# A change to a kernel

A Trainium2 kernel in raw Bass. Each change is traced through the code before it is run; then its result is given, and at the end why.

## The inputs

From the reference program:

~~~python
D_MODEL = 1024
BATCH = 1
SEQ = 256
DEPTH = 2
CHUNK = 64
N_BRANCH = 3
POOL_GROUPS = 4
POOL_GW = 128
POOL_W = POOL_GROUPS * POOL_GW
POOL_WINDOWS = (2, 4, 8, 16)
ML_HEADS = 4
ML_DH = 128
ML_W = ML_HEADS * ML_DH
CONV_W = 4
FOX_HEADS = 8
FOX_DH = 64
FOX_W = FOX_HEADS * FOX_DH
Q_BLOCK = 128
D_FF = 2816
N_EXPERTS = 8
TOP_K = 2
D_FF_EXPERT = 3584
MOE_BLOCK = 128
NORM_EPS = 1e-6
IN_SIZES = (POOL_W, ML_W, ML_W, ML_W, ML_W, ML_HEADS, ML_HEADS, FOX_W, FOX_W, FOX_W, FOX_HEADS, N_BRANCH * D_MODEL)
IN_W = sum(IN_SIZES)
N_DENSE = (DEPTH + 1) // 2
N_MOE = DEPTH // 2
DEPTH_2 = 1
HEAD_DIM = 64
RWKV_HEADS = 6
RWKV_W = RWKV_HEADS * HEAD_DIM
D_DECAY_LORA = 64
D_AAA_LORA = 64
D_GATE_LORA = 128
RWKV_SPLITS = (RWKV_W, RWKV_W, RWKV_W, D_DECAY_LORA, D_AAA_LORA, D_GATE_LORA)
RWKV_COLS = sum(RWKV_SPLITS)
GN_EPS = 64e-5
NSA_Q_HEADS = 6
NSA_KV_GROUPS = 2
NSA_Q_PER_KV = NSA_Q_HEADS // NSA_KV_GROUPS
NSA_W = NSA_Q_HEADS * HEAD_DIM
NSA_N_BRANCH = 3
CMP_LEN = 32
def setup_inputs(seed=0):
    out = dict(first_inputs(seed))
    for name, value in second_inputs(seed + 1).items():
        if name != "x":
            out[name + "_2"] = value
    return out
def setup_inputs(seed=0):
    import zlib
    import numpy as np
    out = dict(_drawn_inputs(seed))
    spreads = {}
    factors = {'ml_b_i': 64.0,
     'post_mix_norm_2': 3.577,
     'pre_ffn_norm_2': 3.566,
     'post_ffn_norm_2': 18.462,
     'rw_k_k_2': 27.071,
     'rw_k_a_2': 4.239,
     'rw_gn_w_2': 4.492,
     'rw_gn_b_2': 5.612,
     'cmp_pe_k_2': 64.0,
     'cmp_pe_v_2': 8.0,
     's5_lam_re_2': 64.0,
     's5_lam_im_2': 26.096,
     's5_log_dt_2': 27.136,
     's5_b_re_2': 37.088,
     's5_b_im_2': 36.808,
     's5_c_re_2': 35.6,
     's5_c_im_2': 36.2,
     'conv_b_2': 3.63,
     'ple_norm_2': 35.787}
    for name, (base, spread) in spreads.items():
        noise = np.random.default_rng([zlib.crc32(name.encode()), seed]).standard_normal(out[name].shape)
        drawn = base * np.exp(spread * noise) if base else spread * noise
        out[name] = __import__('jax').numpy.asarray(drawn.astype(out[name].dtype))
    for name, factor in factors.items():
        out[name] = (out[name] * factor).astype(out[name].dtype)
    return out
~~~

## The kernel

This version passes the check below. Parts that the changes do not touch are left out, as marked.

~~~python
from contextlib import ExitStack
import numpy as np
import concourse.bass as bass
from concourse import mybir
F32 = mybir.dt.float32
I32 = mybir.dt.int32
ALU = mybir.AluOpType
ACT = mybir.ActivationFunctionType
AX = mybir.AxisListType
P = 128
T = 256
TT = T // P
D = 1024
# ... lines 14 to 21 left out
FOX_HEADS, FOX_DH = 8, 64
# ... lines 23 to 25 left out
N_EXPERTS, D_FFE = 8, 3584
RW_HEADS, HD, RW_W = 6, 64, 384
# ... lines 28 to 38 left out
        self.sem, self.n = sem, 0
    def on(self, ins, by=1):
        ins.then_inc(self.sem, by)
        self.n += by
        return ins
# ... lines 44 to 46 left out
    def step(self, ins, signal=None):
# ... lines 48 to 52 left out
class Machine:
# ... lines 54 to 57 left out
        sem = lambda name: ctx.enter_context(nc.semaphore(name))
# ... lines 59 to 75 left out
        self.bank = [ctx.enter_context(nc.psum_tensor(f"bank{i}", [P, 512], F32)) for i in range(8)]
# ... lines 77 to 131 left out
    def mm(self, pe, out, lhsT, rhs, start, stop, signal=None, **kw):
        ins = pe.matmul(out, lhsT, rhs, start=start, stop=stop, **kw)
        if signal is not None:
            signal.on(ins)
        elif self.owed:
            ins.then_inc(self.slabs_used, self.owed)
            self.used += self.owed
            self.owed = 0
        return ins
    def settle(self, pe, signal):
        pe.wait_ge(signal.sem, signal.n)
        if self.owed:
            pe.sem_inc(self.slabs_used, self.owed)
            self.used += self.owed
            self.owed = 0
# ... lines 147 to 230 left out
    m.xT = m.sb("xT", [P, KD, T])
# ... lines 232 to 375 left out
def par(m, name, at=0, j=0, n=1):
    t, r = m.at[(name, at)]
    return m.param[:, t, r + j:r + j + n]
def rmsnorm(m, src, dst, name, l=0, tmp=None, add_to=None, tiles=KD, width=D, extra=None):
    nc = m.nc
    with ExitStack() as ctx:
# ... lines 382 to 384 left out
        with nc.Block() as block:
            @block.scalar
            def _(act):
                act.activation(sq[:], src, ACT.Square).then_inc(sq_ready.sem, 1)
                act.wait_ge(sum_ready.sem, 1)
                act.activation(rstd[:], m.bank[7][:, 0:T // 4], ACT.Sqrt, scale=1.0 / width, bias=m.eps[:, 0:1]).then_inc(root_ready.sem, 1)
# ... lines 391 to 466 left out
def first_projections(m, l, jobs, put, small_loads):
    nc = m.nc
    pairs = [(key, q, last) for key in jobs for q, last in ((0, False), (2, True))]
    with ExitStack() as ctx:
# ... lines 471 to 474 left out
        with nc.Block() as block:
# ... lines 476 to 498 left out
            def _(act):
                for h in range(0 if l else 2):
                    act.activation(m.hT[:, 4 * h:4 * h + 4, :], m.xT[:, 4 * h:4 * h + 4, :], ACT.Square).then_inc(sq_ready.sem, 1)
                act.wait_ge(sum_ready.sem, 1)
                act.activation(rstd[:], m.bank[7][:, 0:T // 4], ACT.Sqrt, scale=1.0 / D, bias=m.eps[:, 0:1]).then_inc(root_ready.sem, 1)
# ... lines 504 to 506 left out
            def _(v):
                k_ = Engine(v, vchain.sem)
                for k in range(0 if l else KD):
                    v.tensor_scalar(xg[:, k, :], m.xT[:, k, :], par(m, "mix_norm_g", l, k), None, ALU.mult).then_inc(xg_ready.sem, 1)
# ... lines 511 to 574 left out
        bank = m.bank[6 + i % 2]
# ... lines 576 to 603 left out
        bank = self.m.bank[6 + i % 2]
# ... lines 605 to 665 left out
def local_mixers(m, l, u, cs, dT, wgrp, wsm, y_pool, raw, qk, mv, mo, fq, gi, gf, ff):
    nc = m.nc
    with ExitStack() as ctx:
# ... lines 669 to 675 left out
        with nc.Block() as block:
# ... lines 677 to 709 left out
            def _(act):
# ... lines 711 to 717 left out
                act.activation(ex[0:4, 0, :], ab[0:4, 0, :], ACT.Exp, scale=-1.0).then_inc(exp_ready.sem, 1)
                act.activation(ex[0:8, 1, :], ab[0:8, 1, :], ACT.Exp, scale=-1.0).then_inc(exp_ready.sem, 1)
# ... lines 720 to 728 left out
                for i in range(2):
                    act.wait_ge(pair_ready.sem, i + 3)
                    act.activation(fq[:, 2 * i:2 * i + 2, :], m.bank[(7, 0)[i]][:].rearrange("p (c n) -> p c n", c=2), ACT.Copy,
                                   scale=FOX_DH ** -0.5)
            @block.vector
            def _(v):
# ... lines 735 to 784 left out
                for g in range(4):
                    v.tensor_scalar(y_pool[:, g, :], half(5 + g // 2, g % 2), par(m, "pool_scale", l, g), None, ALU.mult)
# ... lines 787 to 790 left out
def mlstm(m, l, ctx, qk, mv, mo, gi, gf, y_ml, fill):
# ... lines 792 to 805 left out
    with nc.Block() as block:
        @block.vector
        def _(v):
# ... lines 809 to 828 left out
            def norm(i):
# ... lines 830 to 832 left out
                k.step(v.scalar_tensor_tensor(out=h[:, b, :], in0=h[:, b, :], scalar=par(m, "ml_norm_g", l, i),
# ... lines 834 to 851 left out
        def _(act):
            def weights(i):
                b = i % 2
                act.wait_ge(e_ready.sem, i + 1)
                act.activation(floor[:, b, :], m.bank[0 + b][:, T:2 * T], ACT.Exp, scale=-1.0).then_inc(floor_ready.sem, 1)
# ... lines 857 to 863 left out
            for i in range(ML_HEADS):
# ... lines 865 to 869 left out
                act.activation(sq[:, b, :], h[:, b, :], ACT.Square).then_inc(sq_ready.sem, 1)
                fill.move(act)
                act.wait_ge(ms_ready.sem, i + 1)
                act.activation(rs[:, b, :], m.bank[b][:, 0:T], ACT.Sqrt, scale=1.0 / ML_DH,
# ... lines 874 to 920 left out
def attention(m, name, ctx, heads, put, fill=None, early=None):
    nc = m.nc
    n = len(heads)
    S = m.sb(f"S_{name}", [P, 2, 384], ctx=ctx)
# ... lines 925 to 928 left out
    sc_ready, vchain, s_ready, max_ready, x_ready, p_ready, pt_ready, pt_out, o_ready, o_out = m.signals(10)
# ... lines 930 to 934 left out
    with nc.Block() as block:
        @block.tensor
        def _(pe):
            def scores(i):
# ... lines 939 to 949 left out
                ins.then_inc(sc_ready.sem, 1)
# ... lines 951 to 976 left out
        def _(v):
            k = Engine(v, vchain.sem)
            def soften(i):
                b = i % 2
                v.wait_ge(sc_ready.sem, i + 1)
# ... lines 982 to 1034 left out
class Router:
# ... lines 1036 to 1043 left out
    def clear(self, g, k):
        k.step(g.memset(self.w, 0.0))
        k.step(g.memset(self.count, 0.0))
        k.step(g.memset(self.count[:, N_EXPERTS:N_EXPERTS + 1], 1.0))
# ... lines 1048 to 1067 left out
def merge(m, l, ctx, y_fox, gates, br, router):
# ... lines 1069 to 1071 left out
    added, sq_done, xg_done, sums_ready, part_out, tok_ready, root_ready, turned = m.signals(8)
    part_sums = m.sb(f"part_sums_{l}", [P, T], ctx=ctx) if router else None
    with m.nc.Block() as block:
        @block.tensor
        def _(pe):
            def sums(q):
# ... lines 1078 to 1081 left out
                for k in (2 * q, 2 * q + 1):
                    for c, w, x in ((k % 4, router.w[:, k, :], m.hT), ((k + 2) % 4, router.count, router.sq)):
                        end = k == KD - 1 and x is router.sq
                        m.mm(pe, m.bank[0][32 * c:32 * c + 32, 0:T], w, x[:, k, :], q == 0, q == 3, sums_ready if end else None,
# ... lines 1086 to 1090 left out
            for i in range(KD):
# ... lines 1092 to 1094 left out
                for k in range(4):
                    m.mm(pe, m.bank[i % 4][:, 0:T], w[:, k, i % 4 * P:(i % 4 + 1) * P], y_fox[:, k, :], k == 0, k == 3,
# ... lines 1097 to 1099 left out
            for q in range(4):
                w = m.slab(pe, (l, "out", q // 2))
                for h in range(2):
                    for k in range(KD):
# ... lines 1104 to 1106 left out
                        m.mm(pe, m.bank[4 + q][:, h * T:(h + 1) * T], w[:, k, c:c + P], merged[:, k, :], k == 0, k == KD - 1,
# ... lines 1108 to 1112 left out
            if not router:
                m.settle(pe, pair_ready)
            else:
                sums(3)
                pe.wait_ge(added.sem, 2)
# ... lines 1118 to 1120 left out
                for t in range(TT):
                    m.mm(pe, m.bank[1][:, 16 * t:16 * t + 9], part_sums[:, t * P:(t + 1) * P], router.fold[:, 0:9], True, True,
# ... lines 1123 to 1127 left out
        def _(act):
# ... lines 1129 to 1133 left out
            for q in range(4):
                act.wait_ge(added.sem, q + 1)
                act.activation(squares[:, 2 * q:2 * q + 2, :], m.xT[:, 2 * q:2 * q + 2, :], ACT.Square).then_inc(sq_done.sem, 1)
            if router:
                act.wait_ge(tok_ready.sem, 1)
                act.activation(router.r, m.bank[1][:, 0:32].rearrange("p (t n) -> p t n", t=TT)[:, :, N_EXPERTS], ACT.Sqrt,
                               scale=1.0 / D, bias=m.eps[:, 0:1]).then_inc(root_ready.sem, 1)
# ... lines 1141 to 1145 left out
        def _(v):
# ... lines 1147 to 1163 left out
            for q in range(4):
                v.wait_ge(pair_ready.sem, q + 1)
                ins = v.tensor_tensor(m.xT[:, 2 * q:2 * q + 2, :], m.xT[:, 2 * q:2 * q + 2, :],
                                      m.bank[4 + q][:].rearrange("p (c n) -> p c n", c=2), ALU.add)
                k.step(ins, added)
                for c in (2 * q, 2 * q + 1):
                    to = m.hT if router else m.kept
                    v.tensor_scalar(to[:, c, :], m.xT[:, c, :], par(m, "ffn_norm_g", l, c), None, ALU.mult)\
                        .then_inc(xg_done.sem, 1)
            if router:
# ... lines 1174 to 1177 left out
                for t in range(TT):
                    ins = v.scalar_tensor_tensor(out=router.lg[:, t, :], in0=m.bank[1][:, 16 * t:16 * t + N_EXPERTS],
# ... lines 1180 to 1182 left out
        def _(sp):
            if router:
                sp.dma_start(router.w[:, :, 0:N_EXPERTS], m.a["moe_w_router"][0].rearrange("(k p) e -> p k e", p=P))\
# ... lines 1186 to 1189 left out
def embed(m, pe, i, bank, signal=None):
    w = m.slab(pe, ("2", "ple"))
    for h in range(2):
        for k in range(PLE // P):
            m.mm(pe, m.bank[bank][:, h * T:(h + 1) * T], w[:, k, (2 * i + h) * P:(2 * i + h + 1) * P], m.ple_T[:, k, :],
                 k == 0, k == PLE // P - 1, signal if h == 1 and k == PLE // P - 1 else None)
def gated_ffn(m, name, norm, l, keys, act_tile, act_tile_v, tail, extra_bufs, post=None, extra=None):
# ... lines 1197 to 1200 left out
    with ExitStack() as ctx:
# ... lines 1202 to 1210 left out
        with nc.Block() as block:
            @block.tensor
            def _(pe):
                slab = lambda which, f: m.slab(pe, (keys[which], f // 4 * 512))
                def down(f):
                    pe.wait_ge(act_ready.sem, f + 1)
                    w = slab(2, f)
                    for c in range(KD):
                        signal = down_done if c == KD - 1 else tail_ready if f == nf - 1 and c % 2 else None
                        m.mm(pe, m.bank[4 + c // 2][:, (c % 2) * T:(c % 2 + 1) * T], w[:, f % 4, c * P:(c + 1) * P],
# ... lines 1221 to 1226 left out
                for f in range(nf):
# ... lines 1228 to 1231 left out
                    for h in range(2):
                        w = slab(h, f)
                        for k in range(KD):
                            if post and f == 0 and h == 0:
                                pe.wait_ge(xg_ready.sem, k + 1)
                            m.mm(pe, m.bank[f % 4][:, h * T:(h + 1) * T], w[:, k, (f % 4) * P:(f % 4 + 1) * P],
# ... lines 1238 to 1259 left out
                if post:
                    pe.wait_ge(p_in.sem, 1)
                    embed(m, pe, 0, 2)
                    for q in range(4):
                        pe.wait_ge(last_sq.sem, q + 1)
                        for c in (2 * q, 2 * q + 1):
                            for j in range(4):
                                m.mm(pe, m.bank[0][32 * j:32 * j + 32, 0:T // 4], m.ones[:, 0:32], xg[:, c, 64 * j:64 * j + 64],
# ... lines 1268 to 1274 left out
                m.settle(pe, down_done)
            @block.scalar
            def _(act_e):
                k = Engine(act_e, achain.sem)
                root = lambda n: act_e.activation(rstd[:], m.bank[7][:, 0:T // 4], ACT.Sqrt, scale=1.0 / D,
# ... lines 1280 to 1282 left out
                for c in range(KD if post else 0):
                    act_e.wait_ge(x_ready.sem, c // 2 + 1)
                    act_e.activation(xg[:, c, :], m.xT[:, c, :], ACT.Copy, scale=par(m, norm, l, c)).then_inc(xg_ready.sem, 1)
                    act_e.activation(m.hT[:, c, :], m.xT[:, c, :], ACT.Square).then_inc(sq_ready.sem, 1)
# ... lines 1287 to 1292 left out
                for q in range(0 if post else 4):
                    act_e.wait_ge(h_out.sem, q + 1)
                    act_e.activation(m.hT[:, 2 * q:2 * q + 2, :], m.xT[:, 2 * q:2 * q + 2, :], ACT.Square)
                if post:
# ... lines 1297 to 1299 left out
                    for q in range(4):
                        act_e.wait_ge(h_out.sem, q + 1)
                        last_sq.on(act_e.activation(xg[:, 2 * q:2 * q + 2, :], m.hT[:, 2 * q:2 * q + 2, :], ACT.Square))
                    act_e.wait_ge(last_sums.sem, 1)
                    last_root.on(act_e.activation(rstd[:], m.bank[0][:, 0:T // 4], ACT.Sqrt, scale=1.0 / D, bias=m.eps[:, 0:1]))
            @block.vector
            def _(v):
# ... lines 1307 to 1314 left out
                if post:
                    for c in range(0, KD, 2):
                        two, x = raw[:, 0, :].rearrange("p (a n) -> p a n", a=2), m.xT[:, c:c + 2, :]
# ... lines 1318 to 1336 left out
                for q in range(4):
# ... lines 1338 to 1344 left out
                    else:
                        k.step(ins, h_out)
                        for c in (2 * q, 2 * q + 1):
                            v.tensor_scalar(xg[:, c, :], m.xT[:, c, :], par(m, "mix_norm_g", 1, c), None, ALU.mult)
# ... lines 1349 to 1358 left out
def dense_ffn(m):
# ... lines 1360 to 1369 left out
    def tail(v, q, ps):
        return v.tensor_tensor(m.xT[:, 2 * q:2 * q + 2, :], m.xT[:, 2 * q:2 * q + 2, :], ps, ALU.add)
    gated_ffn(m, "ffn", "ffn_norm_g", 0, ("ffg", "ffu", "ffd"), silu, times_up, tail, [])
def conv_ffn(m):
    m.ahead = 10 ** 6
    nf = D_FF // P
    def tap(j, f):
        r = j * 2 * nf + f
        return par(m, "conv_w_2", 0, r) if r < P else par(m, "conv_w_2", P, r - P)
    def bias(f):
        return par(m, "conv_b_2", 0, f) if f < nf else par(m, "conv_b_2", nf, f - nf)
# ... lines 1381 to 1405 left out
LAST = N_EXPERTS - 1
NO_ROW = LAST * CAP
def waves(e):
    return WAVES if e < N_EXPERTS - 1 else (WAVES[0], (16, 11))
def plan_experts(m):
    a = m.a
    for e in range(N_EXPERTS):
# ... lines 1413 to 1421 left out
class Experts:
    def __init__(self, m, ctx):
# ... lines 1424 to 1447 left out
        self.spread = sb("spread", [P, 2, N_EXPERTS + 1, T])
        self.steps = sb("steps", [1, 3 * N_STEPS + 1], I32)
        self.sel = sb("sel", [P, TT, CAP])
        self.selT = sb("selT", [P, GRP, T])
# ... lines 1452 to 1455 left out
        self.ye = sb("ye", [P, GRP, T])
        self.stepf = sb("steps_f", [1, 3 * N_STEPS + 1])
        self.ids = sb("ids", [1, 2, N_EXPERTS])
        self.active, self.rank = sb("active", [1, N_EXPERTS]), sb("rank", [1, N_EXPERTS])
        self.eq = sb("eq", [1, N_EXTRA, N_EXPERTS])
        self.job = sb("job", [1, N_EXTRA])
class Prepared:
# ... lines 1463 to 1536 left out
    def vector(self, v, part):
# ... lines 1538 to 1541 left out
        if part == 0:
            v.tensor_copy(LR, par(m, "s5_lam_re_2", 0, 0, NT))
            k.step(v.tensor_copy(LI, par(m, "s5_lam_im_2", 0, 0, NT)))
# ... lines 1545 to 1591 left out
class Routes:
    def __init__(self, m, x, ctx):
# ... lines 1594 to 1598 left out
        self.diag = x.selT[:, 0:TT, 0:P]
    def start(self):
        self.vchain, self.gchain, self.consts, self.mask_ready, self.pos_ready, self.e_ready, self.top_ready, self.h_out, \
            self.first_sel, self.diag_ready, self.rb_ready, self.rb_out = self.m.signals(12)
# ... lines 1603 to 1609 stand in the diff
    w_in, some_ready, pair_ready, sig_ready, hid_ready, down_done, step_added, steps_ready = m.signals(8)
    index_ready, token_ready, pchain = m.signals(3)
    picked, brought = (Signal(x) for x in m.fetch)
    written, zero_ready, zero_in, pairs_ready, weighed = m.signals(5)
# ... lines 1614 to 1621 left out
    with nc.Block() as block:
        @block.tensor
        def _(pe):
            def locate(e):
                pe.wait_ge(token_ready.sem, 1)
                pe.wait_ge(sel_ready.sem, e)
                for t in range(TT):
                    m.mm(pe, m.bank[4][:, 0:CAP], x.token[:, t, :], x.sel[:, t, :], t == 0, t == TT - 1,
                         gath if t == TT - 1 else None)
            def gather(e):
                for g in range(GRP):
                    for t in range(TT):
                        for cg in range(4):
                            end = g == GRP - 1 and t == TT - 1 and cg == 3
                            m.mm(pe, m.bank[4 + g // 2][32 * cg:32 * cg + 32, (g % 2) * T:(g % 2 + 1) * T],
                                 x.sel[:, t, 32 * g:32 * g + 32], x.h_tok[:, t, cg * T:(cg + 1) * T], t == 0 and g % 2 == 0,
                                 t == TT - 1, gath if end else None, skip_group_check=True)
            def expand(key, e, w, banks, ready, q0=0, q1=KD // 2):
                nb = waves(e)[w][1]
                for q in range(q0, q1):
                    s = m.slab(pe, (key, e, w, q))
                    for kk in range(2):
                        k = 2 * q + kk
                        for g in range(GRP):
                            for cg in range(4):
                                end = k == KD - 1 and g == GRP - 1 and cg == 3
                                m.mm(pe, banks[g][32 * cg:32 * cg + 32, 0:32 * nb], x.he[:, e % 2, g, k, :],
                                     chunk(s[:, kk, :], cg, nb), k == 0, k == KD - 1, ready if end else None,
                                     skip_group_check=True)
                    m.done_with_slab()
            def contract(e, w):
                nb = waves(e)[w][1]
                for b in range(nb):
                    s = m.slab(pe, ("ed", e, w, b // 4))
                    for g in range(GRP):
                        for cg in range(4):
                            first, last = w == 0 and b == 0, w == 1 and b == nb - 1
                            end = last and g == GRP - 1 and cg == 3
                            m.mm(pe, DN[g // 2][32 * cg:32 * cg + 32, (g % 2) * T:(g % 2 + 1) * T], x.actT[w][:, g, b, :],
                                 s[:, b % 4, cg * T:(cg + 1) * T], first and g % 2 == 0, last, d_done if end else None,
# ... lines 1662 to 1664 left out
            def bring():
                pe.wait_ge(weighed.sem, 2)
                for t in range(TT):
                    for c in range(KD):
                        ins = pe.transpose(SC[c // 2][:, c % 2 * T + t * P:c % 2 * T + (t + 1) * P],
# ... lines 1670 to 1676 stand in the diff
                    for g in range(GRP):
# ... lines 1678 to 1684 stand in the diff
                    e = (n % 2) * 4 + j
                    m.mm(pe, DN[j // 2][:, (j % 2) * T:(j % 2 + 1) * T], m.onehot[0:8, e, :], x.rowT[:, n // 2, :], True, True,
                         sp_ready if j == 3 else None)
            pe.wait_ge(rt.consts.sem, 1)
# ... lines 1689 to 1700 left out
            for i, src in enumerate((x.pos, x.g)):
                for t in range(TT):
                    c = i * T + t * P
                    m.mm(pe, m.bank[6][0:8, c:c + P], src[:, t, :], m.ident[:], True, True,
                         rows_ready if i == 1 and t == 1 else None)
            for t in range(TT):
                m.mm(pe, m.bank[7][:, t * P:(t + 1) * P], m.ones[:], rt.diag[:, t, :], True, True, rt.rb_ready if t else None)
            for e in range(N_EXPERTS):
# ... lines 1709 to 1737 left out
                if e + 1 < N_EXPERTS:
                    locate(e + 1)
                if e == LAST:
# ... lines 1741 to 1748 stand in the diff
                    for k in range(KD):
                        ins = pe.matmul(m.bank[b][:, 0:T], w[:, k, :], m.hT[:, k, :], start=k == 0, stop=k == KD - 1)
                ins.then_inc(pair_ready.sem, 1)
                pe.wait_ge(hid_ready.sem, i + 1)
                for q in range(KD):
# ... lines 1754 to 1759 stand in the diff
                act.wait_ge(sp_ready.sem, n + 1)
                for j in range(2):
                    ins = act.activation(x.spread[:, n // 2, (n % 2) * 4 + 2 * j:(n % 2) * 4 + 2 * j + 2, :],
                                         DN[j][:].rearrange("p (e n) -> p e n", e=2), ACT.Copy)
                ins.then_inc(sp_out.sem, 1)
            for q in range(4):
                part = x.h_tok[:, q // 2, :].rearrange("p (c b r) -> p b c r", c=4, r=32)[:, q % 2 * 4:q % 2 * 4 + 4]
                act.activation(part, m.bank[2 + q][:].rearrange("p (b c r) -> p b c r", c=4, r=32), ACT.Copy,
                               scale=router.r[:, q // 2:q // 2 + 1]).then_inc(rt.h_out.sem, 1)
# ... lines 1769 to 1776 left out
            for e in range(N_EXPERTS):
                if e:
                    act.wait_ge(d_done.sem, e)
                    if e >= 2:
                        act.wait_ge(written.sem, 64 * (e - 1))
                    act.activation(x.ye[:, 0:2, :], DN[0][:].rearrange("p (g n) -> p g n", g=2), ACT.Copy).then_inc(ye_ready.sem, 1)
                    act.wait_ge(ye_ready.sem, 2 * e)
                    for cg in range(4):
                        act.dma_start(x.y_rows[(e - 1) * CAP:e * CAP, cg * T:(cg + 1) * T].rearrange("(g r) n -> r g n", r=32),
                                      x.ye[32 * cg:32 * cg + 32]).then_inc(written.sem, 16)
# ... lines 1787 to 1799 left out
            act.wait_ge(d_done.sem, N_EXPERTS)
            act.wait_ge(written.sem, 64 * LAST)
            act.activation(x.ye[:, 0:2, :], DN[0][:].rearrange("p (g n) -> p g n", g=2), ACT.Copy).then_inc(ye_ready.sem, 1)
# ... lines 1803 to 1806 left out
        def _(v):
# ... lines 1808 to 1824 left out
            def combine(e):
                v.wait_ge(d_done.sem, e + 1)
                if e:
                    v.wait_ge(written.sem, 64 * e)
                v.tensor_copy(x.ye[:, 2, :], DN[1][:, 0:T]).then_inc(ye_ready.sem, 1)
# ... lines 1830 to 1832 left out
                for g in range(GRP):
                    ins = v.scalar_tensor_tensor(out=x.selT[:, g, :], in0=x.spread[:, 0, e, :], scalar=x.slot[:, g:g + 1],
# ... lines 1835 to 1855 left out
                k.step(v.tensor_scalar(x.h_tok[:, t, :], x.h_tok[:, t, :], x.pair_g[:, t, 0:1], None, ALU.mult))
                k.step(v.scalar_tensor_tensor(out=x.h_tok[:, t, :], in0=x.second, scalar=x.pair_g[:, t, 1:2], in1=x.h_tok[:, t, :],
                                              op0=ALU.mult, op1=ALU.add), weighed)
            def add(n):
# ... lines 1860 to 1866 stand in the diff
                nf = D_FFE // P
                v.memset(x.rank[:], 1.0)
                k.step(v.tensor_scalar(x.active[:], x.count[:], float(CAP), None, ALU.is_gt))
                k.step(v.tensor_tensor_scan(x.rank[:], x.rank[:], x.active[:], 0.0, ALU.mult, ALU.add))
                jn = x.ids[:, 0, 0:N_EXTRA].rearrange("p (j a) -> p j a", a=1).broadcast_to([1, N_EXTRA, N_EXPERTS])
# ... lines 1872 to 1878 left out
                k.step(v.tensor_scalar(x.stepf[:, 3 * N_STEPS:], x.rank[:, N_EXPERTS - 1:], float(nf), 1.0, ALU.mult, ALU.add))
                v.tensor_copy(x.steps[:], x.stepf[:]).then_inc(steps_ready.sem, 1)
                v.tensor_scalar(x.spread[:, 0, N_EXPERTS, :], x.spread[:, 0, N_EXPERTS - 1, :], -1.0, float(2 * CAP - 1),
                                ALU.mult, ALU.add)
                v.tensor_copy(x.spread[:, 1, N_EXPERTS, :], x.spread[:, 1, N_EXPERTS - 1, :])
# ... lines 1884 to 1919 left out
            for e in range(N_EXPERTS):
# ... lines 1921 to 1925 left out
                for w, (b0, nb) in enumerate(waves(e)):
# ... lines 1927 to 1939 left out
                    if w == 0 and e + 1 < N_EXPERTS:
# ... lines 1941 to 1944 left out
                if e + 1 < N_EXPERTS:
                    located(e + 1)
                if e == LAST:
                    add(1)
                if e + 1 < N_EXPERTS:
                    gathered(e + 1)
# ... lines 1951 to 1957 stand in the diff
                v.scalar_tensor_tensor(out=x.some, in0=one(0), scalar=float(CAP), in1=one(1), op0=ALU.is_ge,
                                       op1=ALU.mult).then_inc(some_ready.sem, 1)
                v.wait_ge(pair_ready.sem, i + 1)
                v.wait_ge(some_ready.sem, i * 2 + 1)
                v.tensor_tensor(x.some, x.some, m.bank[5][:, 0:T], ALU.mult).then_inc(some_ready.sem, 1)
                v.wait_ge(sig_ready.sem, i + 1)
                v.wait_ge(some_ready.sem, i * 2 + 2)
                v.tensor_tensor(x.hidden, x.some, x.most, ALU.mult).then_inc(hid_ready.sem, 1)
                v.wait_ge(down_done.sem, i + 1)
                for q in range(4):
# ... lines 1968 to 1973 stand in the diff
            k.step(g.memset(rt.tri[:], 1.0))
            k.step(g.affine_select(out=rt.tri[:], in_=rt.tri[:], compare_op=ALU.is_gt, fill=0.0, base=0,
                                   pattern=[[1, P]], channel_multiplier=-1))
            k.step(g.iota(x.iota[:], pattern=[[1, CAP]], base=0, channel_multiplier=0,
# ... lines 1978 to 1982 left out
            for i in range(2):
                k.step(g.iota(x.ids[:, i, :], pattern=[[1, N_EXPERTS]], base=1 - i, channel_multiplier=0,
                              allow_small_or_imprecise_dtypes=True))
            k.step(g.memset(x.stepf[:], 0.0))
            k.step(g.memset(x.stepf[:, 0:1], float(N_EXPERTS)))
            k.step(g.memset(x.stepf[:, N_STEPS:N_STEPS + 1], float(N_EXPERTS - 1)))
# ... lines 1989 to 2002 left out
            for e in range(1, N_EXPERTS):
# ... lines 2004 to 2009 left out
            g.wait_ge(he_ready.sem, N_EXPERTS)
# ... lines 2011 to 2018 left out
        def _(sp):
# ... lines 2020 to 2027 left out
            sp.wait_ge(at_ready.sem, half * N_EXPERTS)
            sp.wait_ge(weighed.sem, 2)
            sp.wait_ge(prep.masks_done.sem, 1)
            sp.sem_inc(step_added.sem, 1)
            with sp.Fori(0, count(sp)) as i:
                e = sp.value_load(x.steps[0:1, bass.ds(i + N_STEPS, 1)], min_val=0, max_val=N_EXPERTS - 1)
                f = sp.value_load(x.steps[0:1, bass.ds(i + 2 * N_STEPS, 1)], min_val=0, max_val=D_FFE // P - 1)
                sp.wait_ge(step_added.sem, i + 1)
# ... lines 2036 to 2056 left out
class Second:
# ... lines 2058 to 2094 left out
    def project(self):
# ... lines 2096 to 2099 left out
        xg1, xg, sq1, sq2 = slot(5, 0, KD, T), self.gates[:, 0:KD, :], mixT, rw[:, 0:KD, :]
# ... lines 2101 to 2111 left out
        with ExitStack() as ctx:
# ... lines 2113 to 2123 left out
            xg_ready, xg1_ready, squared, sum_ready, root_ready, rsum_ready, spread, h_done, bc_turned, bc_out = m.signals(10)
            moved = lambda eng, key, n: eng.wait_ge(rota.out.sem, at[key] + n)
            with m.nc.Block() as block:
                @block.tensor
                def _(pe):
                    def feature(key, c, n=P, src=m.hT, each=None):
                        w, b = m.slab(pe, ("2", key)), rota.bank(pe)
                        for i in range(KD):
                            if each:
                                pe.wait_ge(each.sem, i + 1)
                            m.mm(pe, b[0:n, 0:T], w[:, i, c:c + n], src[:, i, :], i == 0, i == KD - 1,
                                 rota.ready if i == KD - 1 else None)
                    def sums(sq, b):
                        for i in range(KD):
                            for j in range(4):
                                m.mm(pe, m.bank[b][32 * j:32 * j + 32, 0:T // 4], m.ones[:, 0:32], sq[:, i, 64 * j:64 * j + 64],
                                     i == 0, i == KD - 1, sum_ready if i == KD - 1 and j == 3 else None)
                    def tokens(key, c, t, each=None):
                        w, b = m.slab(pe, ("2", key)), rota.bank(pe)
                        for i in range(KD):
                            if each:
                                pe.wait_ge(each.sem, i + 1)
                            m.mm(pe, b[:, 0:P], m.hT[:, i, t * P:(t + 1) * P], w[:, i, c:c + P], i == 0, i == KD - 1,
# ... lines 2147 to 2158 left out
                    pe.wait_ge(squared.sem, 2)
                    sums(sq1, 7)
                    pe.wait_ge(squared.sem, 4)
                    sums(sq2, 6)
# ... lines 2163 to 2243 left out
                    m.settle(pe, rota.ready)
                @block.scalar
                def _(act):
                    def copy(dst, n=P, w=T, scale=1.0):
                        b = rota.take(act)
                        rota.out.on(act.activation(dst, b[0:n, 0:w], ACT.Copy, scale=scale))
                    def raw_in(n):
                        if n >= 4:
                            act.wait_ge(shifted.sem, n - 3)
                        copy(raw[:, n % 4, 1:])
# ... lines 2254 to 2261 stand in the diff
                    root_ready.on(act.activation(r2, rsum, ACT.Sqrt, scale=1.0 / D, bias=m.eps[:, 0:1]))
                    act.wait_ge(spread.sem, 1)
                    for h in range(2):
                        root_ready.on(act.activation(rs[:, h, :], m.bank[6][:, h * T:(h + 1) * T], ACT.Copy))
# ... lines 2266 to 2269 left out
                    bc_out.on(act.activation(self.CT[2], m.bank[4][:, T:2 * T].rearrange("p (a n) -> p a n", a=2), ACT.Copy,
                                             scale=-1.0))
# ... lines 2272 to 2280 left out
                    act.activation(t1, kk, ACT.Square).then_inc(sq_ready.sem, 1)
# ... lines 2282 to 2294 left out
                    for j in range(3):
                        copy(q[:, j, :], scale=HD ** -0.5)
# ... lines 2297 to 2304 left out
                    for p in range(3):
                        b = rota.take(act)
                        rota.out.on(act.activation(sw[:, p, :], b[:, 0:T], ACT.Sigmoid, bias=par(m, "rw_w0_2", 0, p)))
                        b = rota.take(act)
                        rota.out.on(act.activation(av[:, p, :], b[:, 0:T], ACT.Sigmoid, bias=par(m, "rw_a0_2", 0, p)))
# ... lines 2310 to 2316 left out
                    act.activation(t1, t1, ACT.Exp, scale=-1.0).then_inc(exps.sem, 1)
# ... lines 2318 to 2331 left out
                def _(v):
                    s = Engine(v, vchain.sem)
                    def shift(j, key, n):
# ... lines 2335 to 2337 left out
                        s.step(v.scalar_tensor_tensor(out=rw[:, j, :], in0=rw[:, j, :], scalar=par(m, "shift_mu_2", 0, j),
                                                      in1=raw[:, b, 1:T + 1], op0=ALU.mult, op1=ALU.add), shifted)
                    for i in range(KD):
                        xg_ready.on(v.tensor_scalar(xg[:, i, :], m.xT[:, i, :], par(m, "final_norm_g", 0, i),
                                                    par(m, "pre_mix_norm_2", 0, i), ALU.mult, ALU.mult))
                    for i in range(KD):
                        xg1_ready.on(v.tensor_scalar(xg1[:, i, :], m.xT[:, i, :], par(m, "final_norm_g", 0, i), None, ALU.mult))
# ... lines 2345 to 2357 left out
                    for i in range(KD):
                        h_done.on(v.tensor_tensor(m.hT[:, i, :], xg[:, i, :], rs[:, 0, :], ALU.mult))
                        if i in (3, 5, 7):
                            j = i // 2 - 1
# ... lines 2362 to 2367 stand in the diff
                    for j in range(3):
                        shift(3 + j, "k", j)
                    for p in range(3):
                        ins = v.tensor_scalar(kk[:, p, :], k[:, p, :], par(m, "rw_k_k_2", 0, p), None, ALU.mult)
# ... lines 2372 to 2380 left out
                    for p in range(3):
                        ins = v.tensor_scalar(t2[:, p, :], av[:, p, :], -1.0, par(m, "rw_k_a_2", 0, p), ALU.add, ALU.mult)
                    s.step(ins)
                    s.step(v.scalar_tensor_tensor(out=k, in0=t2, scalar=1.0, in1=k, op0=ALU.add, op1=ALU.mult))
                    for p in range(3):
                        ins = v.tensor_scalar(bonus[:, p, :], k[:, p, :], par(m, "rw_r_k_2", 0, p), None, ALU.mult)
# ... lines 2387 to 2420 left out
                def _(g_):
# ... lines 2422 to 2444 left out
                    for x in range(2):
                        name = ("cmp_pe_k_2", "cmp_pe_v_2")[x]
                        for gr in range(2):
                            for e in range(2):
                                rows_ = slice(64 * e, 64 * e + 64)
                                src = kv[rows_, x + (0 if gr == e else 4), :].rearrange("p (n c e) -> p n c e", c=8, e=2)
                                for a8 in range(2):
                                    pe_ = par(m, name, 0, 8 * a8, 8)[rows_].rearrange("p (c a) -> p c a", a=1)\
# ... lines 2453 to 2467 left out
    def attend(self):
# ... lines 2469 to 2485 left out
        with ExitStack() as ctx:
# ... lines 2487 to 2490 left out
            mat_ready, mat_out, turned, turned_out, lm_ready, x_in, p_ready, pp_out, dx_ready, dxt_ready, x_out, xt_out, \
                sc_ready, s_ready, max_ready, e_ready, sm_ready, pt_ready, pt_out, o_ready, o_out, vchain, gchain, late_ready, late_out, late_in, angled, summed = m.signals(28)
# ... lines 2493 to 2498 left out
            with m.nc.Block() as block:
                @block.tensor
                def _(pe):
# ... lines 2502 to 2511 left out
                    def scores(i):
# ... lines 2513 to 2520 left out
                        sc_ready.on(ins)
# ... lines 2522 to 2538 left out
                    def project(key, j, out, signal=None):
                        w = m.slab(pe, ("2", key))
                        for k in range(KD):
                            m.mm(pe, out, w[:, k, j * P:(j + 1) * P], m.hT[:, k, :], k == 0, k == KD - 1,
# ... lines 2543 to 2626 left out
                    m.settle(pe, late_ready)
                @block.vector
                def _(v):
# ... lines 2630 to 2634 left out
                    def soften(i):
                        b = i % 2
                        v.wait_ge(sc_ready.sem, i + 1)
# ... lines 2638 to 2649 left out
                    def late_shift(u):
# ... lines 2651 to 2653 left out
                        k.step(v.scalar_tensor_tensor(out=x, in0=x, scalar=par(m, "shift_mu_2", 0, mu),
# ... lines 2655 to 2700 left out
                def _(act):
# ... lines 2702 to 2719 left out
                    for i, (src, dst, t) in enumerate(turns):
                        act.wait_ge(turned.sem, i + 1)
                        turned_out.on(act.activation(dst[:, t, :], m.bank[4 + i % 4][:, 0:RW_W], ACT.Copy,
                                                     scale=-1.0 if src is self.beta else 1.0))
                    powers(0)
                    powers(1)
                    for n in range(1, LEVELS + 2):
# ... lines 2727 to 2747 left out
                        if n >= LEVELS:
                            x = self.table[:, :, n - LEVELS, :]
                            act.activation(x, x, ACT.Sin, scale=2.0 * PI_INSIDE)
# ... lines 2751 to 2787 left out
    def scan(self):
# ... lines 2789 to 2794 left out
        R = flat_(self.PP).rearrange("p (t n) -> p t n", t=TT)
# ... lines 2796 to 2803 left out
        with ExitStack() as ctx:
# ... lines 2805 to 2817 left out
            with m.nc.Block() as block:
                @block.tensor
                def _(pe):
# ... lines 2821 to 2886 left out
                    def out(q, k0, k1):
                        w = m.slab(pe, ("2", "out", q // 4))
                        for k in range(k0, k1):
                            ins = m.mm(pe, m.bank[OB[q // 2]][:, q % 2 * T:(q % 2 + 1) * T], w[:, k, q % 4 * P:(q % 4 + 1) * P],
                                       mixT[:, k, :], k == 3 and q % 2 == 0, k == KD - 1, out_ready if k == KD - 1 else None,
                                       skip_group_check=True)
                    def summed_up(b):
# ... lines 2894 to 2896 left out
                        for c in (2 * b, 2 * b + 1):
                            for j in range(4):
                                m.mm(pe, m.bank[7][32 * j:32 * j + 32, 0:T // 4], m.ones[:, 0:32], osq[:, c, 64 * j:64 * j + 64],
# ... lines 2900 to 2963 left out
                    m.settle(pe, out_ready)
                    pe.wait_ge(osum_ready.sem, osum_ready.n)
                @block.vector
                def _(v):
# ... lines 2968 to 3027 left out
                    for h in range(2):
                        ins = v.scalar_tensor_tensor(out=gl[:, h, :], in0=us[:, h, :], scalar=par(m, "s5_d_2", 0, h),
# ... lines 3030 to 3033 left out
                    for b in range(4):
                        v.wait_ge(osq_ready.sem, b + 1)
                        for i in range(2):
                            ins = v.tensor_scalar(m.hT[:, 2 * b + i, :], m.bank[OB[b]][:, i * T:(i + 1) * T],
                                                  par(m, "post_mix_norm_2", 0, 2 * b + i), None, ALU.mult)
# ... lines 3039 to 3056 left out
                def _(act):
                    def sine(t):
                        sin.on(act.activation(table[:, :, t, :], table[:, :, t, :], ACT.Sin, scale=2.0 * PI_INSIDE))
# ... lines 3060 to 3078 left out
                    act.activation(sq, O, ACT.Square).then_inc(sq_ready.sem, 1)
                    act.wait_ge(var_ready.sem, 1)
                    for p in range(3):
                        ins = act.activation(sq[:, p, :], m.bank[2 + p // 2][:, (p % 2) * T:(p % 2 + 1) * T], ACT.Sqrt,
                                             scale=1.0 / HD, bias=m.eps[:, 1:2])
                    root.on(ins)
                    act.wait_ge(normed.sem, 1)
                    for p in range(3):
                        ins = act.activation(O[:, p, :], O[:, p, :], ACT.Identity, scale=par(m, "rw_gn_w_2", 0, p),
                                             bias=par(m, "rw_gn_b_2", 0, p))
# ... lines 3089 to 3096 left out
                    for b in range(4):
                        act.wait_ge(out_ready.sem, 2 * b + 2)
                        osq_ready.on(act.activation(osq[:, 2 * b:2 * b + 2, :], m.bank[OB[b]][:].rearrange("p (a n) -> p a n", a=2),
                                                    ACT.Square))
# ... lines 3101 to 3126 left out
def last_norms(m):
    nc, a = m.nc, m.a
    ORDER = (0, 2, 1, 3, 4, 6, 5, 7)
    with ExitStack() as ctx:
# ... lines 3131 to 3135 left out
        with nc.Block() as block:
            @block.tensor
            def _(pe):
                def sums(src, c, signal):
                    for k in range(KD):
                        for j in range(4):
                            m.mm(pe, m.bank[7][32 * j:32 * j + 32, c:c + T // 4], m.ones[:, 0:32], src[:, k, 64 * j:64 * j + 64],
                                 k == 0, k == KD - 1, signal if k == KD - 1 and j == 3 else None)
                def gate(n, k):
                    w = m.slab(pe, ("2", "pgate", n // 4))
                    m.mm(pe, m.bank[n // 2][:, n % 2 * T:(n % 2 + 1) * T], w[:, k, n % 4 * P:(n % 4 + 1) * P], m.xT[:, k, :],
# ... lines 3147 to 3177 left out
            def _(act):
# ... lines 3179 to 3184 left out
                act.activation(g[:], e[:], ACT.Square).then_inc(sq_ready.sem, 1)
                act.wait_ge(sum_ready.sem, 1)
                act.activation(r2[:], m.bank[7][:, T // 4:T // 2], ACT.Sqrt, scale=1.0 / D, bias=m.eps[:, 0:1]).then_inc(root_ready.sem, 1)
# ... lines 3188 to 3193 left out
            def _(v):
# ... lines 3195 to 3200 left out
                for k in range(KD):
                    k_.step(v.scalar_tensor_tensor(out=sq[:, k, :], in0=m.hT[:, k, :], scalar=par(m, "post_ffn_norm_2", 0, k),
                                                   in1=m.bank[6][:, 0:T], op0=ALU.mult, op1=ALU.mult))
                    v.tensor_tensor(m.xT[:, k, :], m.xT[:, k, :], sq[:, k, :], ALU.add).then_inc(x_ready.sem, 1)
# ... lines 3205 to 3210 left out
                for i, n in enumerate(ORDER):
                    v.wait_ge(sig_ready.sem, i + 1)
                    k_.step(v.tensor_tensor(e[:, n, :], e[:, n, :], g[:, n, :], ALU.mult))
                    v.tensor_tensor(e[:, n, :], e[:, n, :], m.xT[:, n, :], ALU.add).then_inc(out_ready.sem, 1)
# ... lines 3215 to 3268 left out
~~~

## The check

Each version is built for the chip and then run in the instruction-level simulator with its race detector on. The run must end, and the outputs must be finite and agree with the reference within bounds. A version can fail by a data race, a semaphore race, a deadlock, NaN or inf, wrong values, a read of memory that it has not written, or a refusal by the build. The simulator fills memory that was never written with NaN and refuses most reads of bytes that still belong to an earlier tile.

## Change 1, to the kernel above

~~~diff
--- before.py
+++ after.py
@@ -1603,7 +1603,7 @@
 def experts(m, x, prep, router, rt):
     nc = m.nc
     G, U, DN = m.bank[0:3], m.bank[3:6], m.bank[6:8]
-    SC = [m.bank[i] for i in range(4)]
+    SC, LAST_SC = [m.bank[i] for i in range(4)], [m.bank[i] for i in range(4, 8)]
     chunk = lambda ap, cg, nb: ap.rearrange("p (b c r) -> p c b r", c=4, r=32)[:, cg]
     gath, he_ready, g_ready, sg_ready, u_ready, mul_done, at_ready, d_done, ye_ready, sc_ready, added, sel_ready, selT_ready, \
         rows_ready, rows_out, sp_ready, sp_out, vchain = m.signals(18)
@@ -1670,7 +1670,6 @@
                                            x.h_tok[:, t, c * P:(c + 1) * P], m.ident[:])
                 sc_ready.on(ins)
             def scatter(e):
-                pe.wait_ge(added.sem, 1)
                 pe.wait_ge(ye_ready.sem, 2 * (e + 1))
                 pe.wait_ge(selT_ready.sem, 1)
                 for hf in range(2):
@@ -1678,7 +1677,7 @@
                         for cg in range(4):
                             r = slice(32 * cg, 32 * cg + 32)
                             end = hf == 1 and g == GRP - 1 and cg == 3
-                            m.mm(pe, SC[cg][:, hf * T:(hf + 1) * T], x.ye[r, g, hf * P:(hf + 1) * P], x.selT[r, g, :],
+                            m.mm(pe, LAST_SC[cg][:, hf * T:(hf + 1) * T], x.ye[r, g, hf * P:(hf + 1) * P], x.selT[r, g, :],
                                  g == 0, g == GRP - 1, sc_ready if end else None, skip_group_check=True)
             def spread(n):
                 for j in range(4):
@@ -1741,8 +1740,8 @@
                     bring()
                 pe.wait_ge(at_ready.sem, half * e + half)
                 contract(e, 1)
-            scatter(N_EXPERTS - 1)
-            m.settle(pe, sc_ready)
+            m.settle(pe, d_done)
+            pe.wait_ge(added.sem, 1)
             with pe.Fori(0, count(pe)) as i:
                 pe.wait_ge(w_in.sem, i * 48 + 48)
                 for b, w in ((4, wg), (5, wu)):
@@ -1754,6 +1753,8 @@
                     ins = pe.matmul(m.bank[q // 2][:, (q % 2) * T:(q % 2 + 1) * T], x.wd[:, q * P:(q + 1) * P], x.hidden,
                                     start=True, stop=True)
                 ins.then_inc(down_done.sem, 1)
+            scatter(N_EXPERTS - 1)
+            m.settle(pe, sc_ready)
         @block.scalar
         def _(act):
             def spread_out(n):
@@ -1860,7 +1861,7 @@
                 v.wait_ge(sc_ready.sem, n)
                 for cg in range(4):
                     ins = v.tensor_tensor(m.xT[:, 2 * cg:2 * cg + 2, :], m.xT[:, 2 * cg:2 * cg + 2, :],
-                                          SC[cg][:].rearrange("p (c n) -> p c n", c=2), ALU.add)
+                                          (SC, LAST_SC)[n - 1][cg][:].rearrange("p (c n) -> p c n", c=2), ALU.add)
                 ins.then_inc(added.sem, 1)
             def plan_steps():
                 wide = lambda ap: ap.rearrange("p (a c) -> p a c", a=1).broadcast_to([1, N_EXTRA, N_EXPERTS])
@@ -1951,7 +1952,6 @@
                 if e in (3, 5):
                     prep.vector(v, e // 2 - 1)
             combine(N_EXPERTS - 1)
-            add(2)
             with v.Fori(0, count(v)) as i:
                 c = v.value_load(x.steps[0:1, bass.ds(i, 1)], min_val=0, max_val=N_EXPERTS)
                 one = lambda part: x.spread[:, part, bass.ds(c, 1), :].rearrange("p a n -> p (a n)")
@@ -1968,6 +1968,7 @@
                     ins = v.tensor_tensor(m.xT[:, 2 * q:2 * q + 2, :], m.xT[:, 2 * q:2 * q + 2, :],
                                           m.bank[q][:].rearrange("p (c n) -> p c n", c=2), ALU.add)
                 ins.then_inc(step_added.sem, 1)
+            add(2)
         @block.gpsimd
         def _(g):
             k = Engine(g, rt.gchain.sem)
@@ -2254,8 +2255,9 @@
                     for h in range(2):
                         squared.on(act.activation(sq1[:, 4 * h:4 * h + 4, :], m.xT[:, 4 * h:4 * h + 4, :], ACT.Square))
                     for h in range(2):
-                        act.wait_ge(xg1_ready.sem, 4 * h + 4)
-                        squared.on(act.activation(sq2[:, 4 * h:4 * h + 4, :], xg1[:, 4 * h:4 * h + 4, :], ACT.Square))
+                        for i in range(4 * h, 4 * h + 4):
+                            ins = act.activation(sq2[:, i, :], m.xT[:, i, :], ACT.Square, scale=par(m, "final_norm_g", 0, i))
+                        squared.on(ins)
                     act.wait_ge(sum_ready.sem, 1)
                     root_ready.on(act.activation(r1, m.bank[7][:, 0:T // 4], ACT.Sqrt, scale=1.0 / D, bias=m.eps[:, 0:1]))
                     act.wait_ge(rsum_ready.sem, 1)
@@ -2362,6 +2364,7 @@
                             v.wait_ge(rota.ready.sem, j + 1)
                             rota.out.on(v.tensor_tensor(kv[:, j, :], m.bank[j][:, 0:T], rs[:, 0, :], ALU.mult))
                     v.wait_ge(xg1_ready.sem, KD)
+                    v.wait_ge(squared.sem, 4)
                     v.wait_ge(root_ready.sem, 4)
                     for i in range(KD):
                         v.tensor_tensor(m.xT[:, i, :], xg1[:, i, :], rs[:, 1, :], ALU.mult)
~~~

### Trace

1. The hunks, in order.
 - Names: `LAST_SC` = banks 4 to 7, beside `SC` = banks 0 to 3.
 - `scatter`: `pe.wait_ge(added.sem, 1)` goes; the output becomes `LAST_SC[cg]`.
 - PE tail: `scatter(N_EXPERTS - 1)` and `settle(sc_ready)` move behind the `Fori`; `settle(d_done)` and `added >= 1` stand before it.
 - `add(n)` picks bank set `(SC, LAST_SC)[n - 1]`.
 - Vector: `add(2)` moves behind its `Fori`.
 - `project`, ACT: `sq2` comes from `m.xT` with `scale=par(final_norm_g)` instead of from `xg1`; the `xg1_ready` waits go.
 - `project`, vector: `squared >= 4` is added before `m.xT` is overwritten.

2. Bank set per `add`. `bring` transposes into `SC[c // 2]`, c = 0..7, banks 0 to 3, and raises `sc_ready` to 1. `add(1)` waits 1 and takes index 0, `SC`. `scatter` raises `sc_ready` to 2 and `add(2)` takes index 1, `LAST_SC`. Writers and readers name the same banks.

3. Who last used banks 4 to 7 when `scatter` starts with no loop trip? Banks 6 and 7 are `DN`, read by ACT's `x.ye[:, 0:2, :]` copy and the vector's `x.ye[:, 2, :]` copy, one `ye_ready` increment each per expert. `scatter(7)` waits `ye_ready >= 16`; eight experts give 16, so both last copies are finished. Banks 4 and 5 belong to `U` and to `locate`/`gather`. PE waits `at_ready >= half * 7 + half` before `contract(7, 1)`; that semaphore announces the activated tiles from which `contract` reads, and the final `ye` copies come later still. The exact `U` read sits in lines left out, but `actT` depends on it.

4. With trips, bank 4 (gate) and bank 5 (up) are consumed before `hid_ready` i + 1: the vector reads bank 5 into `x.some`, and `sig_ready` follows ACT's work on bank 4. PE waits `hid_ready` before its down matmuls, so the later `scatter` finds both free.

5. Banks 0 to 3 in the loop. The down matmuls write `m.bank[q // 2]`. On the first trip the earlier reader is `add(1)`; the new `added >= 1` covers it. `add(1)` stands at e == LAST before `combine`, and needs only `sc_ready` 1 from `bring`, which PE issues before `contract(7, 1)`. No cycle arises. On a later trip, PE passes `hid_ready` i + 2, which the vector raises after its add of trip i, so the banks have been read.

6. Matmul groups in `scatter`. Each cg has row tile 32·cg and its own bank 4 + cg, so two row tiles never write one bank. Within a bank, hf = 0 runs g = 0..GRP-1 to its end before hf = 1 starts at columns 256 to 511. The Trainium skill's PSUM page says `first_mm` clears bits over the bank but not data, so the finished half survives. MATMULs complete in program order, and the sole increment sits on the last.

7. `settle(d_done)`. `contract` signals `d_done` once per expert, so `n` is 8 when the line is traced, and all eight occur before it. Owed slab releases go out by `sem_inc` after those matmuls finish. The closing settle waits `sc_ready` at 2, one from `bring` and one from `scatter`. Both counts are reachable.

8. What does `add(2)` read in `m.xT`, and does a wait cover the last writer? Zero trips: the writer is `add(1)`; then `combine(7)` raises `ye_ready` from the vector, PE waits 16, and the scatter raises `sc_ready` 2, on which `add(2)` waits. That chain passes through a later vector completion, so it covers `add(1)`.

9. One or more trips: the final trip writes `m.xT` in four adds, with `step_added` on the last, and `add(2)` follows. Its only wait is `sc_ready >= 2`. PE's `scatter` waits `ye_ready` and `selT_ready`, both raised before the loop, and nothing for that trip's add. Thus xT[0:2] is read back four vector instructions after its write without a semaphore. The Trainium skill's VectorE page says the DRAIN does not make a same-engine read-after-write safe, though there one intervening op cleared the measured case. A strict detector could report this, only if the loop runs.

10. Does it run? `count` comes from `x.rank`, built from `x.active` = `x.count` > `CAP`. `ye` has `GRP` groups of 32 rows; `gather` with `bank[4 + g // 2]` and `DN[1][:, 0:T]` alone for the third group show GRP = 3, so CAP is 96. 256 tokens with two choices over eight experts average 64. An overload needs one expert above 96, half again the mean; no router input appears in `factors`. Zero trips looks likely but is not proved by the printed lines.

11. With trips, `x.some`, `x.most` and `x.hidden` are written before `scatter` now reads `x.ye` and `x.selT`. Their definitions are left out, so an overlap cannot be decided; it too matters only with a trip. The first trip's weight loads into `wg`, `wu`, `wd` never waited on the scatter, and later trips load into the same buffers, so they need no new order.

12. `project`, ACT. Square of scale · x is (xT · g)², equal to the square of `xg1` = xT · g. `par(...)` yields a [128,1] column; the Trainium skill allows a per-partition pointer scale. m.xT was written in the previous block, and `sq1` reads it in the same way. `squared` still goes 1, 2, 3, 4; increments 3 and 4 sit on the last of four ACT instructions in a strict FIFO, so `sums(sq2, 6)` sees all eight tiles.

13. The lost `xg1_ready` waits ordered only ACT's read of `xg1`, which is gone. The vector still waits `xg1_ready >= KD` before reading `xg1`. Does its overwrite of m.xT race ACT's new reads? It waits `squared >= 4`, and `root_ready >= 4` comes later on ACT anyway.

14. Weighing. With no overflow trip everything is ordered; the riskiest new access is `scatter` overwriting banks 6 and 7, closed by `ye_ready >= 16`. The remaining fault is the unguarded `m.xT` read of step 9, a data race if an expert exceeds 96 tokens. The balanced load makes a pass the likelier forecast.

Verdict before the run: it passes the check (chance of passing: 66 in 100).

### Result

The version failed with a data race.

~~~text
RaceCondition: Single-core race (core 0)
READ(xT) without proper synchronization with prior op WRITE(xT) which is DVE instruction #802, but this READ is only synchronized with DVE instructions through #801.
Prior Instruction I-12077 : DVE TensorTensor wait:S[phase0_23]>=R[DVE_tmp_12062] out=[dt.float32@xT_set:[[2048, 128], [1, 512]]] in=[dt.float32@xT_set:[[2048, 128], [1, 512]], dt.float32@bank0_set:[[512, 128], [1, 512]]] op=AluOpType.add 
Current Instruction I-12084 : DVE TensorTensor wait:S[phase0_9]>=2 out=[dt.float32@xT_set:[[2048, 128], [1, 512]]] in=[dt.float32@xT_set:[[2048, 128], [1, 512]], dt.float32@bank4_set:[[512, 128], [1, 512]]] op=AluOpType.add 
~~~

## Trying a fix

Step 9 found it. Write #802, I-12077, is a trip's bank0 add; read I-12084 is `add(2)`, waiting only phase0_9 >= 2, `sc_ready`. A trip always runs, since `x.rank` times `nf` plus 1.0 is at least 1. Trip i ends with `step_added` at i + 2.

~~~diff
--- before.py
+++ after.py
@@ -1969,4 +1969,5 @@
                                           m.bank[q][:].rearrange("p (c n) -> p c n", c=2), ALU.add)
                 ins.then_inc(step_added.sem, 1)
+                v.wait_ge(step_added.sem, i + 2)
             add(2)
         @block.gpsimd
~~~

SP raises `step_added` to 1 before its loop, and the vector adds one per trip, so i + 2 is reachable and covers all four `m.xT` adds before `add(2)`. The next increment follows the wait. The remaining risk is step 11: `x.some`, `x.most` or `x.hidden` might share bytes with `x.ye` or `x.selT`, whose definitions are partly left out. That would give wrong values, but a pass is likelier. Chance of passing: 77 in 100.

The patched version passed the check.

The run confirms that the added wait closes the reported race and that no later fault the check can see remains; the patched version was not run on a chip. It cures the fault for the check and keeps the whole change. It gives up an overlap: in every trip but the last, the vector now waits for its own adds before it starts the next trip. The reason given for "A trip always runs" assumes that `count`, left out, returns the entry it names.

## Why change 1 failed

The rule comes from the message: a read needs a wait or an explicit drain that covers the write, even on the same engine. `scatter`'s own waits are only for work ahead of the loop, and the last `hid_ready` wait of PE in the loop covers no vector work after the multiply into `x.hidden`, so `sc_ready` says nothing of the last trip's adds. In the passing kernel `add(2)` came first, and the loop's adds were ordered behind it by the later `hid_ready` multiply, PE and `down_done`.

In the measurement that step 9 cites, one intervening op was enough; three intervene here, so it does not show a stale read in this case.

On a chip. Only the checker objects to this; by the code and the pages no harm to the result on a chip follows (not run).

The trace in hindsight. Step 9 found the exact pair, and step 10 threw it away: "Zero trips looks likely". It assumed that the loop serves only experts above `CAP` tokens and estimated routing instead of reading the constants.

Printed lines speak against it. The last `stepf` entry is `rank * float(nf) + 1.0`, never below 1. `stepf[:, 0:1]` is set to `N_EXPERTS` and `stepf[:, N_STEPS:N_STEPS + 1]` to `N_EXPERTS - 1`, a job prepared beforehand. `waves` gives the last expert `(16, 11)`, which stops before block 27, while `D_FFE // P` is 28; the fixed trip presumably supplies the missing block, though the line that would set its block number is not printed. The definition of `count` is left out, but these lines show its likely meaning, and the message, which names a loop add as the prior write, shows that a trip ran.

Step 14 inherited the error: its pass rested on "no overflow trip". Step 8's zero-trip case then does not occur. Step 11's possible overlap of `x.some` or `x.hidden` with `x.ye` or `x.selT` therefore mattered; the patched version keeps that order and passed, so the check found no such fault there.

To carry over. When an update is moved behind a dynamic loop that writes the same tile, even on the same engine, check that its wait covers the last trip's write, and read the trip count from the code that computes it, constant term included, before dismissing the loop as empty.
